# A change to a kernel

A Trainium2 kernel in raw Bass. Each change is traced through the code before it is run; then its result is given, and at the end why.

## The inputs

From the reference program:

~~~python
D_MODEL = 1024
BATCH = 1
SEQ = 512
DEPTH = 1
CHUNK = 64
S5_WIDTH = 512
S5_GROUP = 16
S5_GROUPS = S5_WIDTH // S5_GROUP
S5_STATE = 64
DT_MIN = 1e-3
DT_MAX = 1e-1
MLA_HEADS = 8
QK_NOPE = 64
QK_ROPE = 32
V_HEAD = 64
Q_LORA = 384
KV_LORA = 256
ROPE_THETA = 10000.0
Q_BLOCK = 128
SGU_WIDTH = 512
SGU_GROUPS = 4
SGU_CHUNK = 128
N_BRANCH = 3
BRANCH_WIDTH = 512
FF_HIDDEN = -(-8 * D_MODEL // (3 * 256)) * 256
DEEPNORM_ALPHA = (2 * DEPTH) ** 0.25
DEEPNORM_BETA = (8 * DEPTH) ** -0.25
LN_EPS = 1e-5
RMS_EPS = 1e-6
NEG_INF = -1e30
IN_WIDTHS = (S5_WIDTH, Q_LORA, KV_LORA, QK_ROPE, SGU_WIDTH, SGU_WIDTH, N_BRANCH * D_MODEL)
IN_OFFSETS = tuple(int(o) for o in np.cumsum(IN_WIDTHS)[:-1])
IN_WIDTH = sum(IN_WIDTHS)
_first_inputs = first_inputs
_narrow_inputs = first_inputs
DEPTH_2 = 2
N_MIXERS = 2
N_ATTN_LAYERS = (DEPTH_2 + 1) // 2
N_MLSTM_LAYERS = DEPTH_2 // 2
DIL_CONFIGS = ((128, 1), (512, 4), (2048, 16))
N_GROUPS = len(DIL_CONFIGS)
ATTN_HEADS = 8
def setup_inputs(seed=0):
    out = dict(first_inputs(seed))
    for name, value in second_inputs(seed + 1).items():
        if name != "x":
            out[name + "_2"] = value
    return out
def setup_inputs(seed=0):
    import zlib
    import numpy as np
    out = dict(_drawn_inputs(seed))
    spreads = {}
    factors = {'s5_b_glu': 8.0,
     'attn_norm_2': 8.0,
     'attn_w_in_2': 8.0,
     'attn_w_out_2': 8.0,
     'mlstm_norm_2': 64.0,
     'mlstm_w_in_2': 64.0,
     'mlstm_conv_w_2': 200.0,
     'mlstm_conv_b_2': 200.0,
     'mlstm_ig_bias_2': 200.0,
     'mlstm_fg_bias_2': 200.0,
     'mlstm_head_gain_2': 200.0,
     'mlstm_w_out_2': 64.0,
     'ffn_norm_2': 8.0,
     'ffn_w_in_2': 8.0,
     'ffn_w_out_2': 8.0}
    for name, (base, spread) in spreads.items():
        noise = np.random.default_rng([zlib.crc32(name.encode()), seed]).standard_normal(out[name].shape)
        drawn = base * np.exp(spread * noise) if base else spread * noise
        out[name] = jnp.asarray(drawn.astype(out[name].dtype))
    for name, factor in factors.items():
        out[name] = (out[name] * factor).astype(out[name].dtype)
    return out
~~~

## The kernel

This version passes the check below. Parts that the changes do not touch are left out, as marked.

~~~python
from contextlib import ExitStack
import numpy as np
import concourse.bass as bass
from concourse import mybir
F32 = mybir.dt.float32
F32R = mybir.dt.float32r
I32 = mybir.dt.int32
ALU = mybir.AluOpType
ACT = mybir.ActivationFunctionType
P = 128
SEQ = 512
TB = SEQ // P
D = 1024
KD = D // P
# ... lines 15 to 17 left out
N_RAW, N_SPLIT = 4, 2
# ... lines 19 to 49 left out
RUNS = [
        ("w_mix_out", 8, 8),
        ("w_ff0_in_a", 8, 22), ("w_ff0_out_a", 11, 8), ("w_ff0_in_b", 8, 22), ("w_ff0_out_b", 11, 8),
        ("w_att", 0, 64), ("w_att_out", 8, 8),
# ... lines 54 to 71 left out
RES = {"mix": 0, "ff0": 1, "att": 3, "ff1": 4, "ml": 6, "ff2": 7}
SQ = {"ln0": 0, "ln1": 1, "att": 2, "ff1": 3, "ml": 4, "ff2": 5, "final": 6}
# ... lines 74 to 80 left out
H_SPLIT = {"mix": 8, "ff0": 16, "att": 24, "ff1": 32, "ml": 40, "head": 48, "ff2": 56}
# ... lines 82 to 98 left out
def two_blocks(nc, t, out):
    ctx = ExitStack()
    with ctx:
# ... lines 102 to 109 left out
        S = Sems()
        raw = [sb(f"raw{i}", [P, UNIT]) for i in range(N_RAW)]
        w_hi = [sb(f"w_hi{i}", [P, UNIT], F32R) for i in range(N_SPLIT)]
        w_lo = [sb(f"w_lo{i}", [P, UNIT], F32R) for i in range(N_SPLIT)]
        h_hi = sb("h_hi", [P, KD, SEQ], F32R)
        h_lo = sb("h_lo", [P, KD, SEQ], F32R)
# ... lines 116 to 121 left out
        ones = sb("ones", [P, P])
# ... lines 123 to 128 left out
        ta = sb("ta", [P, SEQ])
        tb = sb("tb", [P, SEQ])
        sq = [sb(f"sq{i}", [P, SEQ]) for i in range(2)]
# ... lines 132 to 157 left out
        ada_row = sq
# ... lines 159 to 191 left out
        q_t = [rstd, sq[0]]
        m_pt = [sq[1], tb]
# ... lines 194 to 215 left out
        ra = ta[0:32, :]
# ... lines 217 to 221 left out
        ml_v = at(16, "ml_v", [P, TB, D])
        ml_h = at(32, "ml_h", [P, KD, SEQ])
        hd_hi = at(32, "hd_hi", [P, KD, SEQ], F32R)
        hd_lo = at(16, "hd_lo", [P, TB, D], F32R)[:].rearrange("p b (k c) -> p k b c", k=KD)
# ... lines 226 to 248 left out
        be = bank("be")
        bf = bank("bf")
        v_banks = [g[0], g[1], be[:], bf[:]]
# ... lines 252 to 258 left out
        def score_bank(i, j):
            first, second, third = (bc, bd, bb) if i else (g[0], g[1], bf[:])
# ... lines 261 to 270 left out
        def wait(eng, name, value):
            if isinstance(value, int):
                if value > 0:
                    eng.wait_ge(S[name], value)
            else:
                eng.wait_ge(S[name], value)
                if eng is not nc.tensor and eng is not nc.sync:
                    eng.nop(nofuse=True)
        def peeled(eng, n, body):
            body(0)
            if n > 1:
                with eng.Fori(1, n) as i:
                    body(i)
        @block.sync
        def _(sp):
            def load(name, size, index, u, slot):
                wait(sp, "units_split", u - N_RAW + 1)
# ... lines 288 to 305 left out
            def load_unit(u):
                name, index, size = UNITS[u]
                load(name, size, index, u, u % N_RAW)
# ... lines 309 to 315 left out
            for u in range(2, len(UNITS)):
                if u == 4:
                    sp.wait_ge(S["h_split"], 8)
# ... lines 319 to 330 left out
                if u in MERGE_OF:
                    for n in LATE_BEFORE.get(MERGE_OF[u], ()):
# ... lines 333 to 338 left out
            for name, size, count in RUNS:
                u0 = FIRST[name]
                if name == "w_att":
                    with sp.Fori(0, 8) as h:
                        for s in range(6):
                            load("w_att_qk", 8, h * 6 + s, h * 8 + (u0 + s), (u0 + s) % N_RAW)
                        for s in range(2):
                            load("w_att_v", 12, h * 2 + s, h * 8 + (u0 + 6 + s), (u0 + 6 + s) % N_RAW)
                    continue
                if name == "w_ml":
                    for s, index in enumerate(ML_ORDER):
                        load(name, size, index, u0 + s, (u0 + s) % N_RAW)
                    continue
                n = count // N_RAW
                if n > 1:
                    with sp.Fori(0, n) as i:
                        for s in range(N_RAW):
                            load(name, size, i * N_RAW + s, i * N_RAW + (u0 + s), (u0 + s) % N_RAW)
                else:
                    n = 0
                for s in range(n * N_RAW, count):
                    load(name, size, s, u0 + s, (u0 + s) % N_RAW)
        @block.gpsimd
        def _(pool):
# ... lines 363 to 367 left out
            def split_unit(size, u, r, w):
                a, hi, lo = raw[r][:, 0:size * P], w_hi[w][:, 0:size * P], w_lo[w][:, 0:size * P]
                landed = (u // N_RAW + 1) * 16
                wait(pool, f"raw_landed{r}", landed)
                wait(pool, "units_used", u - N_SPLIT + 1)
                pool.tensor_tensor(hi, a, zero[:].to_broadcast([P, size * P]), ALU.add)
                pool.drain()
                pool.tensor_tensor(lo, a, hi, ALU.subtract).then_inc(S["units_split"], 1)
            def split_at(size, i, per, u):
                a, hi, lo = (b[:, 0:size * P] for b in (raw[u % N_RAW], w_hi[u % N_SPLIT], w_lo[u % N_SPLIT]))
                wait(pool, f"raw_landed{u % N_RAW}", i * (per // N_RAW * 16) + (u // N_RAW + 1) * 16)
                wait(pool, "units_used", i * per + (u - N_SPLIT + 1))
# ... lines 380 to 385 stand in the diff
                                   ALU.subtract).then_inc(S["units_split"], 1)
            def spread(r):
                return s5_k[:, r, :].unsqueeze(2).to_broadcast([P, 16, 32])
            def product(dst, a, r):
                pool.tensor_tensor(dst, a, spread(r), ALU.mult)
            c_re, c_neg = s5_ca[:, 0, 0, :, :], s5_ca[:, 0, 1, :, :]
# ... lines 392 to 399 left out
            pool.tensor_tensor(c_re, part[0], part[1], ALU.subtract)
# ... lines 401 to 403 left out
            def output_power(n, q):
                re, im = ((20, 14), (23, 24))[n - 1]
                own, cross, op = ((c_re, c_neg, ALU.add), (c_neg, c_re, ALU.subtract))[q]
# ... lines 407 to 410 left out
                pool.drain().then_inc(S["s5_ca"], 1)
            for u in range(18):
                low_part(u)
                if u < 4:
                    output_power(1 + u // 2, u % 2)
            for u in range(18, len(UNITS)):
# ... lines 417 to 430 stand in the diff
                    n = 0
                for s in range(n * N_RAW, count):
                    split_unit(size, u0 + s, (u0 + s) % N_RAW, (u0 + s) % N_SPLIT)
        @block.tensor
        def _(pe):
            def cols_mm(dst, slot, kb, xs, k0=0, used=True, split_after=None, between=None):
                for k in range(kb):
                    if split_after is not None:
                        pe.wait_ge(S["h_split"], split_after + k + 1)
                    if between is not None:
# ... lines 441 to 448 left out
            def tile_mm(dst, slot, k, xs, after=None):
                if after is not None:
                    pe.wait_ge(S["h_split"], after + k + 1)
# ... lines 452 to 468 left out
            def rows_mm(slot, ks, width, xs, first, last, nat=nat):
                for j, k in enumerate(ks):
                    blk = slice(j * width, (j + 1) * width)
                    for b in range(TB):
# ... lines 473 to 476 left out
                        mm = pe.matmul(dst, xs[0][:, k, tok], w_lo[slot][:, blk], start=False,
                                       stop=last and j == len(ks) - 1)
# ... lines 479 to 481 left out
            def token_sums(name):
                for b in range(TB):
                    mm = pe.matmul(be[:, b:b + 1], tb[:, b * P:(b + 1) * P], ones[:, 0:1], start=True, stop=True)
                mm.then_inc(S[name], 1)
            def sum_squares(nth):
                pe.wait_ge(S["sq_added"], nth * 8 + 8)
                token_sums("sq_summed")
            def sum_rows(nth):
                pe.wait_ge(S["sq_added"], nth * 8 + 8)
                pe.matmul(be[:], ones[:], tb[:], start=True, stop=True).then_inc(S["sq_summed"], 1)
            def token_rows(nth, bank):
                pe.wait_ge(S["colv_ready"], nth)
                for b in range(TB):
                    mm = pe.matmul(bank[:, b * P:(b + 1) * P], colv[:, b:b + 1].to_broadcast([P, P]), ident[:],
# ... lines 496 to 507 stand in the diff
                for b in range(TB):
                    mm = pe.matmul(bank[:, b:b + 1], rstd[:, b * P:(b + 1) * P], ident[:, 64:65], start=True, stop=True)
                mm.then_inc(S["rows_ready"], 1)
            def residual(name, kb, xs, nth, shift=False, lead=None, **first):
                u0 = FIRST[name]
                def first_tile():
                    pe.wait_ge(S["res_added"], nth * 8 + 1)
                    pe.matmul(bf[:], ones[:], x[:, 0, :], start=True, stop=True).then_inc(S["ln_shift"], 1)
# ... lines 516 to 522 left out
                if lead is not None:
                    lead()
                    with pe.Fori(1, 4) as i:
# ... lines 526 to 528 left out
            def feed_forward(n):
                for half, ab in enumerate("ab"):
# ... lines 531 to 535 left out
                    def gate_up(i):
                        ready(i * 2 + u0)
                        gate_free(i)
                        cols_mm(first, u0 % 2, 8, (h_hi, h_lo))
# ... lines 540 to 543 left out
                        cols_mm(second, (u0 + 1) % 2, 8, (h_hi, h_lo))
# ... lines 545 to 547 left out
                    else:
                        pe.wait_ge(S["res_added"], added - (n > 0))
                        pair_mm((bc, bd) if n else (first, second), u0, (h_hi, h_lo), H_SPLIT[f"ff{n}"] - 8,
                                late_tile if n else by_tile)
                        if n:
                            sum_rows(SQ[f"ff{n}"])
                            ready(u0 + 2)
                            cols_mm(first, u0 % 2, 8, (h_hi, h_lo))
                            ready(u0 + 3)
                            cols_mm(second, (u0 + 1) % 2, 8, (h_hi, h_lo))
                        with pe.Fori(2 if n else 1, FFH) as i:
# ... lines 559 to 577 left out
            def ada_columns(pair):
                pe.wait_ge(S["ada_copied"], pair + 1)
                for n in (2 * pair, 2 * pair + 1):
                    for half in range(2):
                        c = ADA_CHUNKS[n] * 2 + half
                        at_row = (n % 2 * 2 + half) * P
                        mm = pe.matmul((bd, bf)[pair % 2][:, c:c + 1], ada_row[pair % 2][:, at_row:at_row + P], quads[:], start=True, stop=True)
# ... lines 585 to 592 left out
            def s5_spread():
                pe.wait_ge(S["s5_cols"], 2)
                pe.wait_ge(S["s5_consts"], 48)
                for q, dst in enumerate((bc, be)):
# ... lines 597 to 603 left out
            def s5_kernel():
                pe.wait_ge(S["s5_ca"], 6)
                pe.wait_ge(S["h_split"], 8)
                for c in range(4):
                    for q in range(2):
                        for j in range(4):
                            mm = pe.matmul(bf[32 * j:32 * j + 32, c * P:(c + 1) * P], s5_bs[:, q, 4 * c + j, :],
                                           s5_ca[:, 0:CH, q, 4 * c + j, :], start=q == 0, stop=q == 1)
                mm.then_inc(S["s5_spread"], 1)
            def s5_inputs(c):
# ... lines 614 to 616 left out
                if c == 0:
                    pe.wait_ge(S["h_split"], 8)
# ... lines 619 to 626 left out
            def s5_outputs(c):
                pe.wait_ge(S["s5_kb"], 1)
                wait(pe, "s5_y_read", c)
                for n in range(CH):
                    pe.matmul(be[:, n * NC:SEQ], s5_kb[:, c, n, :], s5_u[:, c, 0:SEQ - n * NC], start=n == 0, stop=False,
                              skip_group_check=True)
                pe.wait_ge(S["s5_h"], c + 1)
                for n in range(CH):
                    for q in range(2):
                        for j in range(4):
                            h_at = j * NC
                            mm = pe.matmul(be[32 * j:32 * j + 32, n * NC + 1:(n + 1) * NC], s5_ca[:, n + 1, q, 4 * c + j, :],
                                           s5_h[q][:, h_at:h_at + NC - 1], start=False, stop=n == CH - 1 and q == 1,
                                           skip_group_check=True)
                mm.then_inc(S["s5_y"], 1)
            def low_rank_sum(k):
                pe.wait_ge(S["c_square"], k + 1)
                for b in range(TB):
                    at_col = k * TB + b
                    mm = pe.matmul(bf[:, at_col:at_col + 1], sq[k % 2][:, b * P:(b + 1) * P], ones[:, 0:1], start=True, stop=True)
                mm.then_inc(S["c_summed"], 1)
            def low_rank_rows(n):
                pe.wait_ge(S["c_ready"], 2 * n + 2)
                for b in range(TB):
                    mm = pe.matmul(bf[:, b * P:(b + 1) * P], colv[:, b:b + 1].to_broadcast([P, P]), ident[:], start=True, stop=True)
# ... lines 652 to 662 left out
            for u in range(18):
                ready(u)
                if u in ROW_UNITS:
# ... lines 666 to 668 left out
                    rows_mm(u % 2, (k, k + 1), 512, (h_hi, h_lo), u == 14, u == 17)
                else:
# ... lines 671 to 673 left out
                    cols_mm(g[u % 2], u % 2, 8, (h_hi, h_lo), split_after=0 if u == 0 else None)
# ... lines 675 to 696 left out
            def sgu_sums():
                pe.wait_ge(S["mla_q_out"], 2)
                pe.wait_ge(S["sgu_ready"], 3)
                pe.matmul(bd, ones[:], sgu_w[:].rearrange("p q i -> p (q i)"), start=True, stop=True).then_inc(S["sgu_mm"], 1)
# ... lines 701 to 708 left out
            def mla_in(h):
# ... lines 710 to 722 left out
                cols_mm(bf[:] if h else bc, u % 2, 2, ckvn, 3)
# ... lines 724 to 738 left out
            def values(e):
# ... lines 740 to 743 left out
                for k in range(b + 1):
                    at_col = i * P + 64 * p
                    mm = pe.matmul(be[64 * p:64 * p + 64, b * P:(b + 1) * P], v_mla[:, k, at_col:at_col + 64],
# ... lines 747 to 762 left out
            def gate_part(m, first, last):
                slot = MERGE_U[m] % 2
                for k in range(first, last):
                    blk = slice(k * P, (k + 1) * P)
                    pe.matmul(g[m % 2], w_hi[slot][:, blk], h_hi[:, k, :], start=k == 0, stop=False)
                    pe.matmul(g[m % 2], w_hi[slot][:, blk], h_lo[:, k, :], start=False, stop=False)
                    mm = pe.matmul(g[m % 2], w_lo[slot][:, blk], h_hi[:, k, :], start=False, stop=k == KD - 1)
                if last == KD:
# ... lines 771 to 804 left out
            for e in range(32):
# ... lines 806 to 815 left out
                n = LATE_AT.get((i, s))
                if n is not None:
# ... lines 818 to 854 left out
                    pair_mm(g, u0, (h_hi, h_lo), H_SPLIT["att"] - 8, by_tile)
# ... lines 856 to 977 left out
            def head_rows(i):
# ... lines 979 to 986 left out
                pe.matmul(bb if i else bf[:], sel8[:, i, :], g_m[:], start=True, stop=True).then_inc(S["ml_rows"], 1)
# ... lines 988 to 1072 left out
        def _(act):
# ... lines 1074 to 1116 left out
            def high_unit(u):
                wait(act, f"raw_landed{u % N_RAW}", u // N_RAW * 16 + 16)
                wait(act, "units_used", u - 1)
                act.activation(w_hi[u % N_SPLIT][:, 0:KD * P], raw[u % N_RAW][:, 0:KD * P], ACT.Copy).then_inc(S["w_high"], 1)
# ... lines 1121 to 1130 left out
            def first_parts(k):
# ... lines 1132 to 1135 left out
                wait(act, "h_split", k - 1)
                scale, shift = ada[:, 8 + k:9 + k], ada[:, k:k + 1]
                act.activation((ta, tb)[k % 2][:], x[:, k, :], ACT.Identity, scale=scale, bias=shift).then_inc(S["h_whole"], 1)
                act.activation(h_hi[:, k, :], x[:, k, :], ACT.Identity, scale=scale, bias=shift).then_inc(S["h_high"], 1)
# ... lines 1140 to 1210 left out
            def key_out(h):
# ... lines 1212 to 1214 left out
                act.activation(k_t[h % 2][0:64, :], (bf if h else bc)[0:64, :], ACT.Copy).then_inc(S["mla_k_out"], 1)
# ... lines 1216 to 1276 left out
            def squares(nth, start_name, start_value, per_tile=0):
                for k in range(KD):
                    act.wait_ge(S[start_name], start_value + per_tile * k)
                    wait(act, "sq_added", nth * 8 + k - 1)
                    act.activation(sq[k % 2][:], x[:, k, :], ACT.Square).then_inc(S["sq_ready"], 1)
            def deviation(nth, eps):
                wait(act, "sq_summed", nth - 1)
                act.activation(colv[:], be[:, 0:TB], ACT.Sqrt, scale=1.0 / D, bias=eps[:]).then_inc(S["std"], 1)
            def norm_tiles(nth, stage, src):
                wait(act, "ln_var", nth + 1)
                act.activation(colv[:], colv[:], ACT.Sqrt, bias=eps_ln[:]).then_inc(S["std"], 1)
                for k in range(KD):
                    wait(act, "x_normed", nth * 8 + k + 1)
                    wait(act, "h_split", H_SPLIT[stage] - 9 + k)
# ... lines 1291 to 1293 left out
                    act.drain().then_inc(S["h_high"], 1)
            def next_tiles(nth, start_value, gain, turned=False):
                for k in range(KD):
                    act.wait_ge(S["res_added"], start_value + k)
                    scale = col(cols, COLS[gain] + k)
                    if turned:
                        act.activation(by_token(h_hi[:, k, :]), by_residue(ta[:]), ACT.Copy, scale=scale)
                        act.drain().then_inc(S["h_high"], 1)
                        act.activation(by_token(x[:, k, :]), by_residue(ta[:]), ACT.Copy)
                        act.drain().then_inc(S["x_turned"], 1)
                    else:
                        act.activation(h_hi[:, k, :], x[:, k, :], ACT.Copy, scale=scale).then_inc(S["h_high"], 1)
                    wait(act, "sq_added", nth * 8 + k - 1)
                    act.activation(sq[k % 2][:], x[:, k, :], ACT.Square).then_inc(S["sq_ready"], 1)
            def deviation_rows(nth):
                wait(act, "sq_summed", nth - 1)
                act.activation(rstd[:], be[:], ACT.Sqrt, scale=1.0 / D, bias=eps_rms[:]).then_inc(S["std"], 1)
            def feed_forward(n):
                for half, ab in enumerate("ab"):
# ... lines 1313 to 1318 left out
                    def scaled(i):
# ... lines 1320 to 1322 left out
                        act.activation(ff_s[:], sq[1 if second else 0][:], ACT.Silu).then_inc(S["ff_silu"], 1)
# ... lines 1324 to 1336 left out
            norm_tiles(0, "ff0", xn)
# ... lines 1338 to 1343 left out
            norm_tiles(1, "att", x)
# ... lines 1345 to 1347 left out
            for k in range(KD):
# ... lines 1349 to 1351 left out
                wait(act, "sq_added", SQ["att"] * 8 + k - 1)
                act.activation(sq[k % 2][:], x[:, k, :], ACT.Square).then_inc(S["sq_ready"], 1)
            deviation_rows(SQ["att"])
            wait(act, "rows_ready", 3)
            act.activation(colv[:], be[:, 0:TB], ACT.Copy)
            act.drain()
            def copy_values(h, p):
                wait(act, "units_used", h * 8 + (FIRST["w_att"] + 8))
# ... lines 1360 to 1381 left out
            def turned(a):
# ... lines 1383 to 1428 left out
            for n in range(8):
                if n == 4:
                    wait(act, "rows_ready", 4)
# ... lines 1432 to 1450 left out
            def head_high(i):
                wait(act, "h_whole", HEAD_WHOLE + i + 1)
                act.activation(hd_hi[:, i, :], whole[i % 2][:], ACT.Copy).then_inc(S["h_high"], 1)
            def head_square(i):
                wait(act, "ml_h_out", i + 1)
                wait(act, "head_summed", i - 1)
                act.activation(sq[i % 2][:], ml_h[:, i, :], ACT.Square).then_inc(S["head_squared"], 1)
# ... lines 1458 to 1460 left out
            def denominator(i):
                wait(act, "ml_num", i + 1)
                act.activation(ta[:], bf[:], ACT.Abs)
# ... lines 1464 to 1485 left out
            next_tiles(SQ["ff2"], RES["ml"] * 8 + 1, "ff2_norm")
            deviation_rows(SQ["ff2"])
            feed_forward(2)
            squares(SQ["final"], "res_added", RES["ff2"] * 8 + 9, 1)
            deviation(SQ["final"], eps_rms)
# ... lines 1491 to 1494 left out
        def _(v):
            def split(hi, lo, src):
                v.tensor_copy(hi, src)
                v.drain()
                v.tensor_tensor(lo, src, hi, ALU.subtract)
            def c1(name, k=0):
                return cols[:, COLS[name] + k:COLS[name] + k + 1]
            v.memset(ones[:], 1.0)
# ... lines 1503 to 1518 left out
            def turns_away(dst, k, a):
                ts(k, a, 1.0 / (2.0 * np.pi), MAGIC, ALU.mult, ALU.add)
                ts(k, k, -MAGIC, None, ALU.add)
                for n, part in enumerate(TURN):
                    v.scalar_tensor_tensor(dst, k, -part, a if n == 0 else dst, ALU.mult, ALU.add)
                    v.drain()
            def first_cols(pair):
                wait(v, "ada_mm", pair + 1)
                scale, shift = slice(8 + 2 * pair, 10 + 2 * pair), slice(2 * pair, 2 * pair + 2)
                bank = (bd, bf)[pair % 2]
# ... lines 1529 to 1531 left out
            def first_low(k):
                wait(v, "h_high", k + 1)
                v.tensor_tensor(h_lo[:, k, :], (ta, tb)[k % 2][:], h_hi[:, k, :], ALU.subtract).then_inc(S["h_split"], 1)
# ... lines 1535 to 1548 left out
            tt(K(30), K(30), K(4), ALU.subtract)
            ts(K(11), K(30), -1.25 * 2.0 ** -15, 768.0, ALU.add, ALU.add)
            ts(K(11), K(11), -768.0, None, ALU.add)
            tt(K(12), K(30), K(11), ALU.subtract)
# ... lines 1553 to 1572 left out
            tt(K(16), K(16), K(17), ALU.subtract)
# ... lines 1574 to 1576 left out
            def power(re, im, a, b):
                tt(K(16), K(a[0]), K(b[0]), ALU.mult)
                tt(K(17), K(a[1]), K(b[1]), ALU.mult)
                tt(K(re), K(16), K(17), ALU.subtract)
# ... lines 1581 to 1593 left out
            def angle(c):
# ... lines 1595 to 1597 left out
                tt(a, a, b, ALU.subtract)
# ... lines 1599 to 1604 left out
            def input_power(s):
                flat = lambda q, n: s5_ba[:, n, q, :, :].rearrange("p c n -> p (c n)")
                other = s5_ca[:, CH, 0, :, :].rearrange("p a b -> p (a b)")
                for q, (first, second, op) in enumerate(((bc, be, ALU.subtract), (be, bc, ALU.add))):
# ... lines 1609 to 1631 left out
            other = ta[:].rearrange("p (a b) -> p a b", a=16)
            for n, (re, im) in ((3, (25, 26)), (4, (27, 28))):
                for q, (own, cross, op) in enumerate(((c_re, c_neg, ALU.add), (c_neg, c_re, ALU.subtract))):
# ... lines 1635 to 1639 left out
            for n, branch in enumerate((0, 2, 1)):
# ... lines 1641 to 1644 left out
            def s5_batch(c):
# ... lines 1646 to 1649 left out
                v.tensor_tensor(grid(ta), b_im, sn, ALU.mult)
                v.tensor_tensor(i, b_im, cs, ALU.mult)
                v.tensor_tensor(grid(tb), b_re, sn, ALU.mult)
                v.drain().then_inc(S["s5_turned"], 1)
                v.tensor_tensor(s5_gr[:], s5_gr[:], ta[:], ALU.add)
                v.tensor_tensor(s5_gi[:], s5_gi[:], tb[:], ALU.subtract)
# ... lines 1656 to 1664 left out
                for dst, first, second, op in ((s5_h[0], s5_cos[c], s5_sin[c], ALU.subtract), (s5_h[1], s5_sin[c], s5_cos[c], ALU.add)):
                    v.tensor_tensor(ta[:], s5_gr[:], first[:], ALU.mult)
                    v.tensor_tensor(tb[:], s5_gi[:], second[:], ALU.mult)
                    v.drain()
                    tt(dst[:], ta[:], tb[:], op)
                v.drain().then_inc(S["s5_h"], 1)
            def s5_y(c):
                wait(v, "s5_y", c + 1)
                by_step = lambda a: a.rearrange("p (s n) -> p s n", s=CH)
                v.scalar_tensor_tensor(s5_yt[c][:].rearrange("p (n s) -> p s n", s=CH), by_step(s5_u[:, c, :]), c1("s5_d", c),
                                       by_step(be[:]), ALU.mult, ALU.add).then_inc(S["s5_y_read"], 1)
                v.drain()
            def low_rank_total(n):
                wait(v, "c_summed", (3, 5)[n])
                wait(v, "c_rows", n)
                part = [bf[:, k * TB:(k + 1) * TB] for k in range(5)]
# ... lines 1681 to 1688 left out
            def low_rank(n, k0, k1, dst, name):
                wait(v, "c_rows", n + 1)
                for k in range(k0, k1):
                    v.scalar_tensor_tensor(rstd[:], cval[:, k, :], c1(name, k - k0), bf[:], ALU.mult, ALU.mult)
# ... lines 1693 to 1720 left out
            def z_low(n):
                wait(v, "s5_gelu", n + 1)
                v.tensor_tensor(z[1][:, n, :], s5_yt[n][:], z[0][:, n, :], ALU.subtract).then_inc(S["z_split"], 1)
# ... lines 1724 to 1731 left out
            def add_square(nth, k):
                wait(v, "sq_ready", nth * 8 + k + 1)
                if k == 0:
                    v.tensor_copy(tb[:], sq[0][:])
                else:
                    v.tensor_tensor(tb[:], tb[:], sq[k % 2][:], ALU.add)
                v.drain().then_inc(S["sq_added"], 1)
            def next_low(stage, k):
                wait(v, "h_high", H_SPLIT[stage] - 8 + k + 1)
                if stage == "ml":
                    v.scalar_tensor_tensor(by_token(h_lo[:, k, :]), by_residue(ta[:]), c1("ml_norm", k), by_token(h_hi[:, k, :]),
                                           ALU.mult, ALU.subtract).then_inc(S["h_split"], 1)
                    return
                v.scalar_tensor_tensor(h_lo[:, k, :], x[:, k, :], c1(f"{stage}_norm", k), h_hi[:, k, :], ALU.mult, ALU.subtract)\
                 .then_inc(S["h_split"], 1)
            def residual(name, nth, gain, k0, squares=None, shift=None, stage=None, rows=False, after=None):
                u0 = FIRST[name]
                def tile(k, s):
                    wait(v, "units_used", k + (u0 + 1))
                    if stage == "ml":
                        wait(v, "x_turned", k)
                        v.drain()
                        v.tensor_tensor(ta[:], g[(u0 + s) % 2], rstd[:], ALU.mult)
                        v.drain()
                        v.tensor_tensor(ta[:], ta[:], x[:, k, :], ALU.add)
                        v.drain().then_inc(S["res_added"], 1)
                        return
                    if rows:
                        v.tensor_tensor(ta[:], g[(u0 + s) % 2], rstd[:], ALU.mult)
                        v.drain()
                        v.tensor_tensor(pick(x, k), ta[:], pick(x, k), ALU.add).then_inc(S["res_added"], 1)
# ... lines 1763 to 1766 left out
                if after is not None:
# ... lines 1768 to 1771 left out
                if squares is None and shift is None:
                    def pair(i):
                        for s in range(2):
                            tile(i * 2 + s, s)
                    peeled(v, 4, pair)
                    return
                if shift is not None:
# ... lines 1779 to 1789 stand in the diff
                        tile(k, k % 2)
                        if k == 1:
                            wait(v, "ln_shift", shift + 1)
# ... lines 1793 to 1799 stand in the diff
                    if stage is not None and k == KD - 1:
                        next_low(stage, k)
                    if k:
                        add_square(squares, k - 1)
                    if stage is not None and k < KD - 1:
                        next_low(stage, k)
                add_square(squares, KD - 1)
# ... lines 1807 to 1810 left out
            def feed_forward(n, gain, k0, nth=None, after=None, **last):
                for half, ab in enumerate("ab"):
# ... lines 1813 to 1815 left out
                    def scaled(i, bank=first, to=sq[0]):
# ... lines 1817 to 1819 left out
                    def hidden(i, bank=second):
                        wait(v, "units_used", i * 2 + (u0 + 2))
                        wait(v, "ff_silu", i + (j0 + 1))
                        v.tensor_tensor(ta[:], ff_s[:], bank, ALU.mult).then_inc(S["ff_mul"], 1)
                        v.drain()
                        split(pick(u_hi, i), pick(u_lo, i), ta[:])
# ... lines 1826 to 1833 left out
                    else:
                        rows_inverse(nth)
                        scaled(0, bank=bc)
                        scaled(1, to=sq[1])
                        hidden(0, bank=bd)
                        hidden(1)
                        with v.Fori(2, FFH) as i:
                            scaled_hidden(i)
                    residual(f"w_ff{n}_out_{ab}", RES[f"ff{n}"] + half, gain, k0, rows=n > 0, **(last if half else {"after": after}))
            def reciprocal_deviation(nth, rows):
                wait(v, "std", nth)
# ... lines 1845 to 1876 stand in the diff
                    v.tensor_scalar(x[:, k, :], x[:, k, :], ALPHA, None, ALU.mult)
                v.drain()
            def glu_out(n):
                wait(v, "glu_sig", n + 1)
                v.scalar_tensor_tensor(ta[:], s5_sin[n][:], 1.0, s5_yt[n][:], ALU.add, ALU.mult)
                v.drain()
                v.tensor_scalar(y_s5[0][:, n, :], ta[:], 0.5, None, ALU.mult)
                v.drain()
                v.scalar_tensor_tensor(y_s5[1][:, n, :], ta[:], 0.5, y_s5[0][:, n, :], ALU.mult, ALU.subtract)
# ... lines 1886 to 1906 left out
            def sgu_gate(q):
                wait(v, "usgu_gelu", q + 1)
                wait(v, "sgu_mm", q + 2)
                v.scalar_tensor_tensor(ta[:].rearrange("p (n i) -> p n i", n=TB), bd.rearrange("p (n i) -> p n i", n=TB),
                                       sgu_gb[:, 0, q:q + 1], sgu_bias[:, q, :].unsqueeze(1).to_broadcast([P, TB, P]), ALU.mult, ALU.add)
                v.drain()
                tt(sgu_u[:, q, :], ta[:], sgu_u[:, q, :], ALU.mult)
# ... lines 1914 to 1935 left out
            def heads_out(i):
                wait(v, "mla_values", i * 8 + 8)
                hi, lo = (y[:, i, :] for y in y_mla)
                v.tensor_copy(hi, be[:])
                v.drain()
                v.tensor_tensor(lo, be[:], hi, ALU.subtract)
                v.drain().then_inc(S["mla_o"], 1)
            def gated(m):
# ... lines 1944 to 1951 left out
                total = partial[:, k, :] if m < 16 else ta[:]
                v.tensor_tensor(total, t_m, partial[:, k, :], ALU.add)
                v.drain().then_inc(S["sig_free"], 1)
                if m >= 16:
                    split(merged[0][:, k, :], merged[1][:, k, :], ta[:])
                    v.drain().then_inc(S["merged"], 1)
            def late_out(first, last):
                wait(v, "ada_mm", 4 + last)
                own, bank = slice(16 + 2 * first, 16 + 2 * last), slice(ADA_COLS + 2 * first, ADA_COLS + 2 * last)
# ... lines 1961 to 2004 left out
            gain, shift = (cols[:, COLS[n]:COLS[n] + 8] for n in ("ln1_g", "ln1_b"))
            tt(ln_cols[:, 0, :], gain, ada[:, 32:40], ALU.mult)
            tt(ln_cols[:, 1, :], shift, ada[:, 32:40], ALU.mult)
            tt(ln_cols[:, 1, :], ln_cols[:, 1, :], ada[:, 24:32], ALU.add)
            ts(ln_cols[:, 2, :], gain, ALPHA, None, ALU.mult)
            ts(ln_cols[:, 3, :], shift, ALPHA, None, ALU.mult)
# ... lines 2011 to 2017 stand in the diff
                    v.tensor_copy(a0, pos_i[:])
                    v.drain()
                    ts(a0, a0, cols[0:32, COLS["inv_freq"]:COLS["inv_freq"] + 1], None, ALU.mult)
                elif k == 1:
                    turns_away(a1, a2, a0)
                elif k == 2:
# ... lines 2024 to 2030 left out
                elif k == 4:
                    digit, place = ta[:, 0:32], ta[:, 32:64]
# ... lines 2033 to 2044 left out
                elif k == 6:
                    fold = ta[:, 64:128]
# ... lines 2047 to 2050 left out
                elif k == 5:
                    own = cols[:, COLS["att_norm"]:COLS["att_norm"] + 8]
                    tt(ln_cols[:, 0, :], cols[:, COLS["ln2_g"]:COLS["ln2_g"] + 8], own, ALU.mult)
                    tt(ln_cols[:, 1, :], cols[:, COLS["ln2_b"]:COLS["ln2_b"] + 8], own, ALU.mult)
                elif k == 7:
                    wait(v, "pos_trig", 1)
                    ts(rope_s[:], rope_s[:], cols[0:32, COLS["rot_sign"]:COLS["rot_sign"] + 1], None, ALU.mult)
# ... lines 2058 to 2064 stand in the diff
            v.reciprocal(rstd[:], rstd[:])
            wait(v, "att_consts", 64)
            v.drain()
            v.tensor_tensor(rope_c[:], rope_c[:], rstd[0:32, :], ALU.mult)
            v.tensor_tensor(rope_s[:], rope_s[:], rstd[0:32, :], ALU.mult)
            v.drain()
            v.memset(rstd[0:32, :], 1.0)
# ... lines 2072 to 2074 left out
            def projection_out(h, p, s):
                wait(v, "units_used", h * 8 + (FIRST["w_att"] + s + 1))
# ... lines 2077 to 2085 left out
            def rotate(h, p, s):
# ... lines 2087 to 2089 left out
                turn = bf[0:32, :]
# ... lines 2091 to 2124 left out
            def swap_out(a):
# ... lines 2126 to 2136 left out
                v.tensor_tensor(eight(40), top, own, ALU.subtract)
                v.tensor_tensor(eight(48), top, other, ALU.subtract)
# ... lines 2139 to 2148 left out
            def head_out(a):
                wait(v, "att_values", a + 1)
                hi, lo = (pick(o, a) for o in (o_hi, o_lo))
                v.tensor_copy(hi, be[:])
                v.drain()
                v.tensor_tensor(lo, be[:], hi, ALU.subtract)
# ... lines 2155 to 2187 left out
            residual("w_att_out", RES["att"], one_col, 0, squares=SQ["ff1"], stage="ff1")
            feed_forward(1, one_col, 0, nth=4, squares=SQ["ml"], stage="ml")
# ... lines 2190 to 2193 left out
            v.tensor_tensor(g_ig[:], bf[0:8, :], rstd[0:8, :], ALU.mult)
            v.tensor_tensor(g_lf[:], bf[32:40, :], rstd[32:40, :], ALU.mult)
            v.drain().then_inc(S["gates_read"], 1)
            def conv(n):
                to = (ta, tb)[n % 2][:]
# ... lines 2199 to 2208 left out
            def gate_sums():
                wait(v, "g_log", 1)
                v.scalar_tensor_tensor(g_lf[:], g_lf[:], -1.0, g_t[:], ALU.mult, ALU.subtract)
# ... lines 2212 to 2219 left out
                tt(g_r[:], g_f[:], g_m[:], ALU.subtract)
            def gate_columns():
                n = 0
                for j in range(TB):
                    for b in range(j, TB):
                        if b == j:
                            tt(g_c[:, n, :], g_ig[:, j * P:(j + 1) * P], g_f[:, j * P:(j + 1) * P], ALU.subtract)
# ... lines 2227 to 2230 left out
            for n in range(8):
# ... lines 2232 to 2236 left out
                if n == 6:
                    wait(v, "g_cols", 1)
                    v.tensor_copy(c_cols[:].rearrange("p n h -> p (n h)"), bf[:, 0:80])
# ... lines 2240 to 2247 left out
            def head_rows(i):
                wait(v, "ml_rows", i + 1)
                wait(v, "ml_w", i)
                v.tensor_tensor(dg[:].rearrange("p (b t) -> p b t", b=TB), (ba if i else be[:]).rearrange("p (b t) -> p b t", b=TB),
                                tri[:].unsqueeze(1).to_broadcast([P, TB, P]), ALU.add)
                v.drain().then_inc(S["ml_diag"], 1)
                v.tensor_scalar(em[i % 2][:], bb if i else bf[:], -1.0, EXP_MAX, ALU.mult, ALU.min)
                v.drain().then_inc(S["ml_em"], 1)
            def head_out(i):
                wait(v, "ml_den_read", i + 1)
                tt(ta[:], ta[:], em[i % 2][:], ALU.max)
                v.reciprocal(ta[:], ta[:])
                v.drain()
                v.tensor_tensor(ml_h[:, i, :], be[:], ta[:], ALU.mult)
# ... lines 2262 to 2282 left out
            def head_low(i):
                wait(v, "h_high", H_SPLIT["head"] - 7 + i)
                in_blocks = lambda a: a.rearrange("p (b c) -> p b c", b=TB)
                v.tensor_tensor(hd_lo[:, i, :], in_blocks(whole[i % 2][:]), in_blocks(hd_hi[:, i, :]), ALU.subtract)\
                 .then_inc(S["h_split"], 1)
# ... lines 2288 to 2307 left out
            residual("w_ml_out", RES["ml"], one_col, 0, squares=SQ["ff2"], stage="ff2")
            feed_forward(2, one_col, 0, nth=6, squares=SQ["final"])
            reciprocal_deviation(7, 5)
            for k in range(KD):
                v.scalar_tensor_tensor(x[:, k, :], x[:, k, :], c1("final_norm", k), bf[:], ALU.mult, ALU.mult)\
# ... lines 2313 to 2322 left out
def _layout(i):
# ... lines 2324 to 2336 left out
    pad_w, pad_b = z(D, 64), z(64)
# ... lines 2338 to 2355 left out
    for n, (wi, wo) in enumerate(ffs):
        a = _blocks(wi).reshape(2, 2, FFH, P, 1024).transpose(1, 2, 0, 3, 4).reshape(2, 2 * FFH, P, 1024)
        for half, ab in enumerate("ab"):
            o[f"w_ff{n}_in_{ab}"] = a[half]
            o[f"w_ff{n}_out_{ab}"] = _blocks(wo[half * FFH * P:(half + 1) * FFH * P])
    wa = i["attn_w_in_2"][0].reshape(D, 3, 3, 8, P)
    o["w_att_qk"] = _blocks(wa[:, :, 0:2].transpose(0, 3, 1, 2, 4).reshape(D, -1))
    o["w_att_v"] = _rows(wa[:, :, 2].transpose(0, 2, 1, 3).reshape(D, -1), 384, 4)
    o["w_att_out"] = _blocks(i["attn_w_out_2"][0])
    wm = i["mlstm_w_in_2"][0]
    wgates = z(D, P)
# ... lines 2367 to 2448 left out
~~~

## The check

Each version is built for the chip and then run in the instruction-level simulator with its race detector on. The run must end, and the outputs must be finite and agree with the reference within bounds. A version can fail by a data race, a semaphore race, a deadlock, NaN or inf, wrong values, a read of memory that it has not written, or a refusal by the build. The simulator fills memory that was never written with NaN and refuses most reads of bytes that still belong to an earlier tile. The race detector takes semaphore waits and drains, with what follows from them, as order. Queue order serves between TensorE's matmuls and transposes, except in the row-tile case below; on another engine it does not order a compute instruction's write after an earlier compute instruction's read, whatever the distance. It also counts as data races, when nothing orders them, two engines on one PSUM bank and 32-partition quadrant, reads included; two matmuls from different row tiles of one tiling mode into one bank and quadrant; and two Pool instructions in which different Q7 cores both read or both write the same 16 partitions, the cores being counted from each operand's start partition. A wait on an engine's compute instruction covers its earlier compute instructions. Most reads of SBUF or PSUM bytes last written under another tensor's name are refused, padding included.

## Change 1, to the kernel above

~~~diff
--- before.py
+++ after.py
@@ -380,6 +380,10 @@
                 pool.tensor_tensor(hi, a, zero[:].to_broadcast([P, size * P]), ALU.add)
                 pool.drain()
                 pool.tensor_tensor(lo, a, hi, ALU.subtract).then_inc(S["units_split"], 1)
+            def low_tiles(stage):
+                for k in range(KD):
+                    pool.wait_ge(S["h_high"], H_SPLIT[stage] - 7 + k)
+                    pool.tensor_tensor(h_lo[:, k, :], (ta, tb)[k % 2][:], h_hi[:, k, :], ALU.subtract).then_inc(S["h_split"], 1)
             def low_part(u):
                 pool.wait_ge(S["w_high"], u + 1)
                 pool.tensor_tensor(w_lo[u % N_SPLIT][:, 0:KD * P], raw[u % N_RAW][:, 0:KD * P], w_hi[u % N_SPLIT][:, 0:KD * P],
@@ -417,14 +421,20 @@
                 split_unit(UNITS[u][2], u, u % N_RAW, u % N_SPLIT)
             for name, size, count in RUNS:
                 u0 = FIRST[name]
+                normed = {"w_ff0_in_a": "ff0", "w_att": "att"}.get(name)
+                if normed is not None:
+                    for s in range(8 if name == "w_att" else N_RAW):
+                        if s == 2:
+                            low_tiles(normed)
+                        split_unit(8 if s < 6 else 12, u0 + s, (u0 + s) % N_RAW, (u0 + s) % N_SPLIT)
                 if name == "w_att":
-                    with pool.Fori(0, 8) as h:
+                    with pool.Fori(1, 8) as h:
                         for s in range(8):
                             split_at(8 if s < 6 else 12, h, 8, u0 + s)
                     continue
                 n = count // N_RAW
                 if n > 1:
-                    with pool.Fori(0, n) as i:
+                    with pool.Fori(int(normed is not None), n) as i:
                         for s in range(N_RAW):
                             split_at(size, i, N_RAW, u0 + s)
                 else:
@@ -496,12 +506,21 @@
                                    start=True, stop=True)
                 mm.then_inc(S["rows_ready"], 1)
             def layer_norm(nth):
+                last = x[:, KD - 1, :]
+                def sums(n, a, start=False, stop=False):
+                    for b in range(TB):
+                        mm = pe.matmul(be[:, n * TB + b:n * TB + b + 1], a[:, b * P:(b + 1) * P], ones[:, 0:1],
+                                       start=start and b == 0, stop=stop and b == TB - 1, skip_group_check=True)
+                    return mm
                 pe.wait_ge(S["x_summed"], nth + 1)
-                pe.matmul(bf[:], ones[:], ta[:], start=True, stop=True).then_inc(S["ln_rows"], 1)
-                for n, a in enumerate((ta, tb)):
-                    for b in range(TB):
-                        mm = pe.matmul(be[:, n * TB + b:n * TB + b + 1], a[:, b * P:(b + 1) * P], ones[:, 0:1], start=True, stop=True)
-                mm.then_inc(S["ln_sum"], 1)
+                sums(0, ta, start=True)
+                sums(1, tb)
+                pe.wait_ge(S["ln_centred"], nth * 8 + 8)
+                sums(0, last)
+                pe.wait_ge(S["sq_ready"], (SQ["ln0"], SQ["ln1"])[nth] * 8 + 8)
+                sums(1, sq[1], stop=True).then_inc(S["ln_sum"], 1)
+                pe.matmul(bf[:], ones[:], ta[:], start=True, stop=False)
+                pe.matmul(bf[:], ones[:], last, start=False, stop=True).then_inc(S["ln_rows"], 1)
                 token_rows(nth + 1, be)
             def inverse_columns(nth, bank):
                 pe.wait_ge(S["colv_ready"], nth)
@@ -1779,11 +1798,15 @@
                     def shifted(k):
                         v.scalar_tensor_tensor(x[:, k, :], bf[:], -1.0 / P, x[:, k, :], ALU.mult, ALU.add)
                         v.drain().then_inc(S["ln_centred"], 1)
+                        if k == KD - 1:
+                            return
                         if k == 1:
                             v.tensor_tensor(ta[:], x[:, 0, :], x[:, 1, :], ALU.add)
                         elif k:
                             v.tensor_tensor(ta[:], ta[:], x[:, k, :], ALU.add)
                         add_square(SQ[f"ln{shift}"], k)
+                        if k == KD - 2:
+                            v.drain().then_inc(S["x_summed"], 1)
                     tile(0, 0)
                     for k in range(1, KD):
                         v.drain()
@@ -1793,7 +1816,6 @@
                             shifted(0)
                         v.drain()
                         shifted(k)
-                    v.drain().then_inc(S["x_summed"], 1)
                     return
                 for k in range(KD):
                     tile(k, k % 2)
@@ -1845,32 +1867,24 @@
                 v.reciprocal(colv[:], colv[:])
                 v.drain().then_inc(S["colv_ready"], 1)
                 wait(v, "rows_ready", rows)
-            def layer_norm(nth, make, stage):
+            def layer_norm(nth, make):
                 mean, square = m_st[:, 0, 0:TB], m_st[:, 1, 0:TB]
-                def centre(first, last):
-                    for k in range(first, last):
-                        v.scalar_tensor_tensor(x[:, k, :], bf[:], -1.0 / D, x[:, k, :], ALU.mult, ALU.add)
-                wait(v, "ln_rows", nth + 1)
-                centre(0, 2)
                 wait(v, "ln_sum", nth + 1)
                 ts(mean, be[:, 0:TB], 1.0 / D, None, ALU.mult)
                 tt(square, mean, mean, ALU.mult)
                 v.scalar_tensor_tensor(colv[:], be[:, TB:2 * TB], 1.0 / D, square, ALU.mult, ALU.subtract)
                 v.drain().then_inc(S["ln_var"], 1)
-                centre(2, 4)
+                v.drain().then_inc(S["sq_added"], 1)
                 wait(v, "std", nth + 1)
                 v.reciprocal(colv[:], colv[:])
                 v.drain().then_inc(S["colv_ready"], 1)
-                centre(4, KD)
-                v.drain()
-                wait(v, "rows_ready", nth + 1)
-                make(0)
-                make(1)
+                wait(v, "ln_rows", nth + 1)
                 for k in range(KD):
-                    wait(v, "h_high", H_SPLIT[stage] - 7 + k)
-                    v.tensor_tensor(h_lo[:, k, :], (ta, tb)[k % 2][:], h_hi[:, k, :], ALU.subtract).then_inc(S["h_split"], 1)
-                    if k + 2 < KD:
-                        make(k + 2)
+                    v.scalar_tensor_tensor(x[:, k, :], bf[:], -1.0 / D, x[:, k, :], ALU.mult, ALU.add)
+                    v.drain()
+                    if k == 0:
+                        wait(v, "rows_ready", nth + 1)
+                    make(k)
                 v.drain()
             def scale_x():
                 for k in range(KD):
@@ -2011,7 +2025,7 @@
             residual("w_mix_out", RES["mix"], ada, 16, shift=0)
             def turned(k):
                 v.tensor_tensor(by_residue(xn[:, k, :]), by_token(x[:, k, :]), by_token(be[:]), ALU.mult).then_inc(S["x_normed"], 1)
-            layer_norm(0, turned, "ff0")
+            layer_norm(0, turned)
             def rope_phase(k):
                 if k == 0:
                     wait(v, "att_consts", 16)
@@ -2058,7 +2072,7 @@
             feed_forward(0, ada, 40, after=rope_phase, shift=1)
             def scaled_tile(k):
                 v.tensor_tensor(x[:, k, :], x[:, k, :], be[:], ALU.mult).then_inc(S["x_normed"], 1)
-            layer_norm(1, scaled_tile, "att")
+            layer_norm(1, scaled_tile)
             for k in range(KD):
                 add_square(SQ["att"], k)
             wait(v, "std", 3)
~~~

### Trace

1. Hunks in order.
   - Pool gains `low_tiles(stage)`: reads `ta`/`tb` and `h_hi`, writes `h_lo`, waits on `h_high`, increments `h_split`.
   - Pool's run loop unrolls the first 4 units of `w_ff0_in_a` and the first 8 of `w_att`, puts `low_tiles` at `s == 2`, and starts its `Fori` loops at 1.
   - PE `layer_norm`: sums accumulate in bank `be`, tile 7 and its square are added there; the `bf` row sum becomes two matmuls. Semaphores `x_summed`, `ln_centred`, `sq_ready`, `ln_sum`, `ln_rows`.
   - Vector `shifted`: tile 7 leaves the `ta` and `tb` sums; `x_summed` moves to k=6.
   - Vector `layer_norm`: centring moves into the `make` loop, a `sq_added` increment is added, and the `h_high` waits and low parts go.
   - Two call sites lose the stage argument.

2. Unit numbering. `w_ff0_in_a` has 22 units: s=0..3 unrolled, n = 22 // 4 = 5, `Fori(1, 5)` gives units 4..19, the tail gives 20 and 21. `w_att`: h=0 is unrolled with sizes 8 for s<6 and 12 after, then `Fori(1, 8)`. For `split_unit` the wait is `(u // N_RAW + 1) * 16`, and `split_at` with i=0 gives the same. Each unit is split once, in order.

3. Can Pool stall the chain at `s == 2`? Units u0 and u0+1 need only earlier units used. `low_tiles` needs `h_high`, which needs `x_normed`, which needs PE's sums; none of these needs unit u0+2. The old split of u0+2 waited for `units_used` u0+1, which on PE follows the first pair's `h_split` waits. Pool stood at the same place before, so no cycle appears in the printed lines.

4. `h_split` values. Stage ff0: H_SPLIT is 16, so Pool waits `h_high` 9..16 and raises `h_split` 9..16. ACT tile k waits `H_SPLIT[stage] - 9 + k`: 7 at k=0, 9 at k=2 (tile 0 consumed), 14 at k=7 (tile 5 consumed). Stage att: Pool raises 17..24; ACT's last wait is 22. Vector's earlier 8 lie before Pool's 9 through `x_normed` and `h_high`, and Vector's later ones come after PE has used all 24. No wait can be met by either of two unordered increments.

5. Pool operands: all SBUF, 128 partitions from partition 0, the same subtract as `low_part` uses. The subtractions do not read one another's output, and every core stays on its own partitions. Old readers of `h_lo` precede through the residual and `x_normed`.

6. PE sums. b=0 of `sums(0, ta, start=True)` clears the written bits of `be` on all four quadrants, since M is 128. Columns 1..7 then find clear bits and overwrite; `sums(0, last)` and `sums(1, sq[1])` find set bits and add. That is the Trainium skill's PSUM rule for one `first_mm` over a bank with disjoint columns. The missing stop on columns 0..6 has no hardware effect by the same page. Tile 7's square is in `sq[7 % 2]`, that is `sq[1]`. Mean and variance therefore cover all eight tiles.

7. Are `x[:, 7]` and `bf` ready? PE waits `ln_centred` at nth*8+8, the drain after the last `shifted`, which also read `bf`. Only then is `bf` rewritten, and Vector reads it after `ln_rows`. Vector reads `be` after `ln_sum`; PE's `token_rows` rewrites it after `colv_ready`. No bank has two engines at once there.

8. `ta`, `tb`, `sq[1]` around the sums. `x_summed` follows a drain after the k=6 additions, and `shifted(7)` returns before touching `ta` or `tb`. ACT's square 7 waits `sq_added` nth*8+6, so `add_square(5)` has finished with `sq[1]`. The eighth `sq_added` comes after `ln_sum`, so the next stage's square 1, which waits for (nth+1)*8, cannot overwrite `sq[1]` early. Counts stay 8 per stage.

9. The new make loop: centre, drain, `make(k)`. Vector writes x only after `ln_rows`, so PE's reads of `last` are past. ACT's first overwrite of `ta` follows `x_normed`, hence `ln_rows`. Ordered.

10. The removed waits. Vector used to wait `h_high` for every tile and read `ta`/`tb` itself, with a closing drain. Now Pool reads them, and Vector leaves `layer_norm` without learning about Pool. What next writes `ta` or `tb` on Vector?

11. After `layer_norm(0)`: `hidden` writes `ta` after `wait(v, "units_used", i * 2 + (u0 + 2))`. PE reaches that value only after its pair, which is given the base `H_SPLIT[f"ff{n}"] - 8` for its per-tile waits; with `tile_mm` waiting `after + k + 1`, the last is 16. So Pool's eight reads precede that write.

12. After `layer_norm(1)`: the next Vector statement is `add_square(SQ["att"], k)` for k=0. It executes `wait(v, "sq_ready", nth * 8 + k + 1)`, value 17, then `v.tensor_copy(tb[:], sq[0][:])`. Pool's k=7 instruction reads `(ta, tb)[7 % 2]`, which is `tb`, after `h_high` 24. Is that read ordered before the copy?

13. What does `sq_ready` 17 imply? ACT issues that square after `norm_tiles(1, "att", x)`, so ACT has passed its k=7 drain, `h_high` 24, and its last `h_split` wait, 22. That covers Pool tiles 0..5: 16 + 6 = 22. Tiles 6 and 7 are not covered. ACT's printed wait before the square is `sq_added` with 16 + 0 - 1 = 15, a Vector event. So `h_high` 24 releases Pool's read of `tb`, while the same ACT queue goes on to release Vector's write of `tb`.

14. Could another path close it? PE waits for `h_split` 24, but Vector waits for no PE event between `x_normed` and this copy; `wait(v, "std", 3)` comes after all eight `add_square` calls. The drain ending `layer_norm` covers Vector only. ACT lines 1345 to 1347 and 1349 to 1351 are left out; a wait there on `h_split` 24 would close it. The old code needed none, since Vector did both the read and the write, with the drain ending `layer_norm` between them, and the diff touches no ACT line.

15. Weighing. Numbering, counts, accumulation and the first norm hold. The forecast is a data race on `tb` at the second norm: Pool's tile-7 subtraction reads `tb` while Vector's `add_square` for att copies `sq[0]` into it, with only `h_high` as a common ancestor. The detector needs no actual overlap in time to report it. The remaining doubt is the omitted ACT lines.

Verdict before the run: it fails with a data race (chance of passing: 20 in 100).

### Result

The version failed with a data race.

~~~text
RaceCondition: Single-core race (core 0)
WRITE(tb) without proper synchronization with prior op READ(tb) which is Pool instruction #271, but this WRITE is only synchronized with Pool instructions through #269.
Prior Instruction I-1797 :  PL TensorTensor wait:S[h_high]>=24 out=[dt.float32r@h_lo_set+3584:[[4096, 128], [1, 512]]] in=[dt.float32@tb_set:[[512, 128], [1, 512]], dt.float32r@h_hi_set+3584:[[4096, 128], [1, 512]]] op=AluOpType.subtract  update:S[h_split]++1
Current Instruction I-12879 : DVE TensorCopy wait:S[sq_ready]>=17 out=[dt.float32@tb_set:[[512, 128], [1, 512]]] in=[dt.float32@sq0_set:[[512, 128], [1, 512]]] 
~~~

## Trying a fix

Steps 12 to 14 found this fault: Pool #271 is `low_tiles("att")` at k=7, released by `h_high` 24, and the DVE write at `sq_ready` 17 is `add_square` at k=0. Coverage through #269 is tile 5. Vector must wait for `h_split` 24 before that loop.

~~~diff
--- before.py
+++ after.py
@@ -2074,4 +2074,5 @@
                 v.tensor_tensor(x[:, k, :], x[:, k, :], be[:], ALU.mult).then_inc(S["x_normed"], 1)
             layer_norm(1, scaled_tile)
+            wait(v, "h_split", H_SPLIT["att"])
             for k in range(KD):
                 add_square(SQ["att"], k)
~~~

`h_split` 24 is the increment of Pool's tile 7 and covers tile 6, so Vector's later writes of `ta` and `tb` follow both reads. No cycle shows: all eight `x_normed` increments precede the wait, and Pool's first two `w_att` units need only feed-forward units already used. Vector's later increments now follow Pool's. The remaining risk is a second fault in left-out lines, such as PE's reuse of `bf` after the later centring. Chance of passing: 84 in 100.

The patched version passed the check.

The run confirms that the wait for `h_split` 24 closes the reported race and that the check finds no other; the patched version was not run on a chip. The patch cures the fault. It gives up the overlap of Pool's last subtractions with Vector's first `add_square` for att, and keeps the rest of the change. The first norm got no new wait, and no run tested a single hunk of the change alone.

## Why change 1 failed

Accesses by two engines to the same bytes, one of them a write, need a semaphore path between them; this rule comes from the check. ACT's last `h_split` wait in `norm_tiles`, for 22, lags two tiles behind, so it cannot supply that path from Pool's tile-7 read of `tb` to Vector's copy.

The kernel before the change was safe because Vector did that subtraction itself, with a drain after the loop.

A chip could be harmed: the Trainium skill's architecture overview says engines run in parallel and unsynchronised access to the same memory is a real hazard. An early copy could corrupt tile 7 of `h_lo`.

The trace in hindsight. Steps 12 and 13 decided it, and they hold: `sq_ready` 17 with `h_split` 22 leaves tiles 6 and 7 uncovered. Step 15 is false in "with only `h_high` as a common ancestor": `x_normed` 16 also precedes both accesses, though it orders neither after the other.

Step 14 left open whether the omitted ACT lines wait for `h_split` 24; the message settles that nothing there orders tile 7 before the copy. Step 11 rests partly on left-out `tile_mm` and pair lines; the patched version adds no wait at the first norm and passes. Steps 3 and 9 likewise lean on partly omitted PE and ACT lines, and the patched version keeps that code.

To carry over. When work moves from one engine to another, list the buffers it reads and writes, and find a semaphore path from each moved access to the next conflicting access on any other engine, the old engine included, whose own queue and drains no longer order it. A wait lagging two tiles behind leaves the last two uncovered.
